# A change to a kernel

A Trainium2 kernel in Tile for eight cores. Each change is traced through the code before it is run; then its result is given, and at the end why.

## The inputs

From the reference program:

~~~python
D_MODEL = 1024
BATCH = 1
SEQ = 512
DEPTH = 1
CHUNK = 64
MIX_WIDTH = D_MODEL
CONV_W = MIX_WIDTH // 2
LRU_W = MIX_WIDTH - CONV_W
N_CONV_HEADS = 8
N_LRU_HEADS = 8
CONV_HD = CONV_W // N_CONV_HEADS
LRU_HD = LRU_W // N_LRU_HEADS
SHORT_CONV_K = 3
LRU_CONV_K = 4
LRU_C = 8.0
N_IN = 3 * CONV_W + 2 * LRU_W
PEER_HEADS = 8
PEER_TOPK = 16
N_KEYS = 128
N_EXPERTS = N_KEYS * N_KEYS
PEER_DK = 128
PEER_DK_HALF = PEER_DK // 2
PEER_BLOCK = 128
EPS = 1e-6
kernel_name = "hybrid_conv_rglru_peer_adaln_block"
_drawn_inputs = setup_float32
def setup_float32(seed: int = 0) -> dict:
    key = jax.random.key(0)
    ks = jax.random.split(key, 24)
    f32 = jnp.float32
    L = DEPTH
    def nrm(k, shape, scale):
        return jax.random.normal(k, shape, f32) * scale
    a8 = jax.random.uniform(ks[13], (L, N_LRU_HEADS, LRU_HD), f32, 0.9, 0.999)
    a_base = a8 ** (1.0 / LRU_C)
    lru_lambda = jnp.log(a_base) - jnp.log1p(-a_base)
    return {
        "x": nrm(ks[0], (BATCH, SEQ, D_MODEL), 1.0),
        "c": nrm(ks[1], (BATCH, D_MODEL), 1.0),
        "w_ada": nrm(ks[2], (L, D_MODEL, 6 * D_MODEL), 0.5 * D_MODEL ** -0.5),
        "b_ada": nrm(ks[3], (L, 6 * D_MODEL), 0.02),
        "norm1_g": 1.0 + nrm(ks[4], (L, D_MODEL), 0.02),
        "w_in": nrm(ks[5], (L, D_MODEL, N_IN), D_MODEL ** -0.5),
        "conv_a_w": nrm(ks[6], (L, SHORT_CONV_K, CONV_W), SHORT_CONV_K ** -0.5),
        "conv_b_w": nrm(ks[7], (L, LRU_CONV_K, LRU_W), LRU_CONV_K ** -0.5),
        "conv_b_b": nrm(ks[8], (L, LRU_W), 0.02),
        "w_r": nrm(ks[9], (L, N_LRU_HEADS, LRU_HD, LRU_HD), LRU_HD ** -0.5),
        "b_r": nrm(ks[10], (L, N_LRU_HEADS, LRU_HD), 0.02),
        "w_i": nrm(ks[11], (L, N_LRU_HEADS, LRU_HD, LRU_HD), LRU_HD ** -0.5),
        "b_i": nrm(ks[12], (L, N_LRU_HEADS, LRU_HD), 0.02),
        "lru_lambda": lru_lambda,
        "gn_a": 1.0 + nrm(ks[14], (L, CONV_W), 0.02),
        "gn_b": 1.0 + nrm(ks[15], (L, LRU_W), 0.02),
        "w_out": nrm(ks[16], (L, MIX_WIDTH, D_MODEL), MIX_WIDTH ** -0.5),
        "norm2_g": 1.0 + nrm(ks[17], (L, D_MODEL), 0.02),
        "w_q": nrm(ks[18], (L, D_MODEL, PEER_HEADS * PEER_DK), D_MODEL ** -0.5),
        "sub_keys": nrm(ks[19], (L, PEER_HEADS, 2, N_KEYS, PEER_DK_HALF), PEER_DK_HALF ** -0.5),
        "expert_u": nrm(ks[20], (L, N_EXPERTS, D_MODEL), D_MODEL ** -0.5),
        "expert_v": nrm(ks[21], (L, N_EXPERTS, D_MODEL), PEER_HEADS ** -0.5),
        "final_g": 1.0 + nrm(ks[22], (D_MODEL,), 0.02),
    }
def setup_float32(seed=0):
    import zlib
    import numpy as np
    out = dict(_drawn_inputs(seed))
    spreads = {}
    factors = {'norm1_g': 5.495,
     'conv_b_b': 3.281,
     'b_r': 53.912,
     'b_i': 48.931,
     'gn_a': 22.112,
     'gn_b': 53.321,
     'norm2_g': 29.417,
     'final_g': 22.299}
    for name, (base, spread) in spreads.items():
        noise = np.random.default_rng([zlib.crc32(name.encode()), seed]).standard_normal(out[name].shape)
        drawn = base * np.exp(spread * noise) if base else spread * noise
        out[name] = __import__('jax').numpy.asarray(drawn.astype(out[name].dtype))
    for name, factor in factors.items():
        out[name] = (out[name] * factor).astype(out[name].dtype)
    return out
def setup_inputs():
    return {k: jnp.asarray(v).astype(jnp.bfloat16) for k, v in setup_float32(0).items()}
~~~

## The kernel

This version passes the check below. Parts that the changes do not touch are left out, as marked.

~~~python
from concourse import mybir
import concourse.bass as bass
from concourse.masks import make_identity
ALL = ("core_a", "core_b", "hbm")
GROUPS = [list(range(8))]
BF = mybir.dt.bfloat16
HF = mybir.dt.float16
F32 = mybir.dt.float32
I32 = mybir.dt.int32
ACT = mybir.ActivationFunctionType
OP = mybir.AluOpType
AX = mybir.AxisListType
EPS = 1e-6
NEG = -3.0e38
def input_shard_spec():
    return {
        "w_ada": (None, None, ALL),
        "b_ada": (None, ALL),
        "conv_a_w": (None, None, ALL),
        "conv_b_w": (None, None, ALL),
        "conv_b_b": (None, ALL),
        "w_r": (None, ALL, None, None),
# ... lines 23 to 29 left out
def kernel(tc, ins, outs):
    nc = tc.nc
    V, S, T, G = nc.vector, nc.scalar, nc.tensor, nc.gpsimd
    def coll(dst, src, stream=None, **kw):
        with tc.collective(replica_groups=GROUPS, shared_outs=[dst], sems=1, stream=stream) as cc:
            (r,) = cc.sems
            inc = cc.remote_dma_broadcast_einops(dst, src, remote_sem=r, **kw)
            cc.wait_inc(r, inc, acquire=[dst])
    pid = nc.sync.partition_id()
    with tc.sbuf_pool(name="const", bufs=1) as cp, \
# ... lines 40 to 42 left out
        def pa(shape, dt):
            return pp.tile(shape, dt, tag="a", bufs=2, name="psa")
        def pb(shape, dt):
            return pp.tile(shape, dt, tag="b", bufs=2, name="psb")
        def pc(shape, dt):
            return pp.tile(shape, dt, tag="c", bufs=4, name="psc")
        def pu2(shape, dt):
            return pp.tile(shape, dt, tag="u", bufs=2, name="psu")
        idf = cp.tile([128, 128], F32, name="idf")
        make_identity(nc, idf[:])
        with tc.sbuf_pool(name="front", bufs=1) as fp:
            crow = fp.tile([9, 128], BF, name="crow")
# ... lines 55 to 57 left out
            rowsA = fp.tile([32, 128], BF, name="rowsA")
            V.memset(rowsA[:], 0.0)
            rowsB = fp.tile([16, 128], BF, name="rowsB")
            wri = fp.tile([128, 2, 64], BF, name="wri")
            cbr = fp.tile([128, 64], BF, name="cbr")
            fgrow = cp.tile([8, 128], BF, name="fgrow")
# ... lines 64 to 80 left out
            def depend(late, early):
                tc.add_manual_dep(late.ins, early.ins.name,
                                  mybir.DependencyInfo(mybir.DependencyClass.Sync, mybir.DependencyReason.DATA), reason="throttle")
            def bulk(out, in_, window=5):
                d = nc.sync.dma_start(out=out, in_=in_)
                for gd in gates_on:
                    depend(d, gd)
                if len(queue) >= window:
                    tc.add_manual_dep(d.ins, queue[-window].ins.name,
                                      mybir.DependencyInfo(mybir.DependencyClass.Sync, mybir.DependencyReason.DATA), reason="throttle")
                queue.append(d)
                return d
            xt = fp.tile([128, 4, 1024], BF, name="xt")
            def loadx(lo):
                for tt in lo:
                    bulk(xt[:, tt, :], ins["x"][0, tt * 128:(tt + 1) * 128, :])
            wada = wp.tile([128, 8, 768], BF, tag="w16", bufs=2, name="wada")
            for k in range(8):
                bulk(wada[:, k, :], ins["w_ada"][0, k * 128:(k + 1) * 128, :])
            win = fp.tile([128, 8, 5, 64], BF, name="win")
            secs = (1, 3, 2, 4, 0)
            def loadw(slot):
                bulk(win[:, :, slot, :], ins["w_in"][0, :, bass.ds(pid * 64 + secs[slot] * 512, 64)].rearrange("(k p) c -> p k c", p=128))
# ... lines 104 to 106 left out
            def uvtile(nm):
                return wp.tile([128, 1024], BF, tag="uv", bufs=16, name=nm)
            us = []
            xown = fp.tile([128, 2, 256], BF, name="xown")
            def loadu(n, win_=5):
                for i in range(len(us), n):
                    u = uvtile("u")
                    bulk(u[:], ins["expert_u"][0, i * 128:(i + 1) * 128, :], win_)
                    us.append(u)
            keys = fp.tile([128, 4, 2, 2, 64], BF, name="keys")
            wq = wp.tile([128, 8, 1024], BF, tag="w16", bufs=2, name="wq")
            def loadug(lo, hi, gate):
                for i in range(lo, hi):
                    u = uvtile("u")
                    depend(bulk(u[:], ins["expert_u"][0, i * 128:(i + 1) * 128, :], 3), gate)
                    us.append(u)
            def loadwq(lo, hi, gate):
                for k in range(lo, hi):
                    d = bulk(wq[:, k, :], ins["w_q"][0, k * 128:(k + 1) * 128, :], 3)
                    depend(d, gate)
            idh = cp.tile([128, 128], HF, name="idh")
            idb = cp.tile([128, 128], BF, name="idb")
            epst = cp.tile([128, 1], F32, name="epst")
            V.memset(epst[:], EPS)
            dum = cp.tile([128, 1], F32, name="dum")
            def preload(fn):
                S.activation(dum[:], epst[:], fn)
            preload(ACT.Tanh)
            ones = cp.tile([128, 256], BF, name="ones")
            V.memset(ones[:], 1.0)
            qpad = cp.tile([128, 8, 2, 64], HF, name="qpad")
            V.memset(qpad[:], 0.0)
            cin = fp.tile([128, 515], HF, name="cin")
            L = slice(64, 128)
            C = slice(0, 64)
            V.memset(cin[L, 0:3], 0.0)
            cina = fp.tile([128, 514], HF, name="cina")
# ... lines 144 to 146 left out
            id2 = cp.tile([128, 64], BF, name="id2")
            id4 = cp.tile([128, 32], F32, name="id4")
            pair = cp.tile([128, 4, 32], F32, name="pair")
# ... lines 150 to 153 left out
            def warm(n, tag="u"):
                pw = (pc if tag == "c" else pu2)([128, 256], F32)
                for _ in range(2 * n):
                    T.matmul(pw[:], ones[:, 0:128], ones[:], start=True, stop=True)
# ... lines 158 to 160 left out
            ch = fp.tile([128, 8], F32, name="ch")
            V.tensor_scalar(ch[:], cT[:, 0:8], 0.5, None, OP.mult)
            cth = fp.tile([128, 8], F32, name="cth")
            S.activation(cth[:], cT[:, 0:8], ACT.Tanh, scale=0.5)
            lam = fp.tile([128, 1], F32, name="lam")[L, :]
            V.tensor_copy(lam, cT[L, 8:9])
            sm = fp.tile([128, 10], F32, name="sm")
            V.tensor_scalar(sm[L, 0:1], lam, -1.0, None, OP.mult)
            V.tensor_tensor(sm[L, 1:2], sm[L, 0:1], lam, OP.max)
            cact = fp.tile([128, 8], HF, name="cact")
# ... lines 171 to 175 left out
            mhalf = cp.tile([128, 1], F32, name="mhalf")
# ... lines 177 to 179 left out
            par = cp.tile([128, 32], F32, name="par")
# ... lines 181 to 189 left out
            cbh = fp.tile([128, 1], BF, name="cbh")
# ... lines 191 to 194 left out
            hb = fp.tile([128, 2], F32, name="hb")
            V.tensor_tensor(hb[L, :], hbp[L, :], par[L, 15:17], OP.add)
            V.tensor_scalar(hb[L, :], hb[L, :], 0.5, None, OP.mult)
            wg = fp.tile([128, 4, 2, 64], HF, name="wg")
            dg = fp.tile([128, 4, 64], HF, name="dg")
            da = fp.tile([128, 3, 64], HF, name="da")
            for t in range(4):
                V.tensor_scalar(wg[L, t, :, :], wri[L, :, :], par[L, 17 + t:18 + t], None, OP.mult)
            ss = fp.tile([128, 4], F32, name="ss")
            xn = xt[:].bitcast(HF)
            rs = fp.tile([128, 4], F32, name="rs")
            xnT = fp.tile([128, 8, 512], HF, name="xnT")
            def xsq(tt, eng):
                junk = fp.tile([128, 1024], BF, tag="junk", bufs=2, name="junk")
                if eng is S:
                    S.activation(junk[:], xt[:, tt, :], ACT.Square, accum_out=ss[:, tt:tt + 1])
                else:
                    V.scalar_tensor_tensor(junk[:], xt[:, tt, :], 1.0, xt[:, tt, :], OP.mult, OP.mult, accum_out=ss[:, tt:tt + 1])
            def xscale(tt, r):
                V.tensor_scalar(xn[:, tt, :], xt[:, tt, :], r, None, OP.mult)
            def xtr(tt):
                pt = pc([128, 8, 128], HF)
                for dt in range(8):
                    T.transpose(pt[:, dt, :], xn[:, tt, dt * 128:(dt + 1) * 128], idh[:])
                return pt
            def xev(tt, pt, eng):
                if eng is S:
                    S.activation(xnT[:, :, tt * 128:(tt + 1) * 128], pt[:], ACT.Copy)
                else:
                    V.tensor_copy(xnT[:, :, tt * 128:(tt + 1) * 128], pt[:])
# ... lines 225 to 229 left out
            adaown = fp.tile([128, 6], F32, name="adaown")
            gada = V.tensor_tensor(adaown[:], ps[:], par[:, 0:6], OP.add)
            ada = cp.tile([128, 8, 6], F32, name="ada")
# ... lines 233 to 235 left out
            par2 = cp.tile([128, 16], F32, name="par2")
# ... lines 237 to 252 left out
            wout = wp.tile([128, 8, 1024], BF, tag="w16", bufs=2, name="wout")
# ... lines 254 to 268 left out
            UT = wp.tile([128, 8, 2048], BF, name="UT")
            ucount = [0]
            pend = []
            def ut(tag=None, mid=None):
                i = ucount[0]
                ucount[0] += 1
                pt = (pc if tag == "c" else pu2)([128, 8, 128], BF)
                for dt in range(8):
                    if mid and dt == 6:
                        mid()
                    T.transpose(pt[:, dt, :], us[i][:, dt * 128:(dt + 1) * 128], idb[:])
                pend.append((i, pt))
            def uc(eng):
                i, pt = pend.pop(0)
                if eng is S:
                    S.activation(UT[:, :, i * 128:(i + 1) * 128], pt[:], ACT.Copy)
                else:
                    V.tensor_copy(UT[:, :, i * 128:(i + 1) * 128], pt[:])
            rlast = [None]
            def rsqrt(nm, src, scale, n):
                w = fp.tile([128, 2, n], F32, tag="rw" + nm, bufs=1, name="rw" + nm)
                V.tensor_scalar(w[:, 0, :], src, scale, EPS, OP.mult, OP.add)
                rlast[0] = G.tensor_tensor(w[:, 1, :], w[:, 0, :], mhalf[:].to_broadcast([128, n]), OP.pow)
                return w[:, 1, :]
            act = wp.tile([128, 16, 8, 4, 16], BF, name="act")
            umm = []
            ust = {}
            def uone(h, i):
                n = i % 2
                if n == 0:
                    ust[0] = pc([128, 2, 256], F32)
                pu = ust[0]
                while ucount[0] < min(16, i + 3):
                    ut()
                    uc(S)
                for dt in range(8):
                    mm = T.matmul(pu[:, n, :], UT[:, dt, i * 128:(i + 1) * 128], H[:, h, :, dt, :], start=(dt == 0), stop=(dt == 7))
                umm.append(mm)
                if n == 1:
                    S.activation(act[:, i - 1:i + 1, :, 2 * h:2 * h + 2, :].rearrange("p i r t q -> p i r (t q)"),
                                 pu[:].rearrange("p i (r t) -> p i r t", r=8), ACT.Gelu)
            def uphase(h, lo, hi):
                for i in range(2 * lo, 2 * hi):
                    uone(h, i)
            A1 = cp.tile([128, 8], F32, name="A1")
            V.scalar_tensor_tensor(A1[:], sc1, 1.0, par[:, 6:14], OP.add, OP.mult)
            sh1h = cp.tile([128, 8], HF, name="sh1h")
            wins = fp.tile([128, 8, 5, 64], HF, name="wins")
            V.tensor_copy(sh1h[:], sh1)
            A2 = cp.tile([128, 8], F32, name="A2")
            V.scalar_tensor_tensor(A2[:], sc2, 1.0, par2[:, 0:8], OP.add, OP.mult)
            def wscale(lo):
                for k in range(8):
                    if lo and k in (1, 4, 7):
                        S.activation(wins[:, k, lo:lo + 2, :], win[:, k, lo:lo + 2, :], ACT.Copy, scale=A1[:, k:k + 1])
                    else:
                        V.tensor_scalar(wins[:, k, lo:lo + 2, :], win[:, k, lo:lo + 2, :], A1[:, k:k + 1], None, OP.mult)
            zbp = pa([128, 4], F32)
            def zbias(c, m, w):
                for k in range(8):
                    T.matmul(zbp[0:m, c:c + 1], w(k), sh1h[:, k:k + 1], start=(k == 0), stop=(k == 7))
            zbias(0, 128, lambda k: win[:, k, 0:2, :].rearrange("p a b -> p (a b)"))
            warm(3)
            xev(0, pt0, S)
            wscale(0)
            zb = fp.tile([128, 4], F32, name="zb")
            xev(1, pt1, V)
            V.tensor_copy(zb[:, 0:1], zbp[:, 0:1])
            for t in range(4):
                V.tensor_scalar(dg[L, t, :], idf[L, 64:128], par[L, 17 + t:18 + t], None, OP.mult)
            wscale(2)
            for k in range(8):
                gw = G.tensor_scalar(wins[:, k, 4, :], win[:, k, 4, :], A1[:, k:k + 1], None, OP.mult)
            HS = (slice(0, 256), slice(256, 512))
            def ft(nm, dt=F32, shape=(128, 512)):
                return fp.tile(list(shape), dt, name=nm)
            Z = slice(0, 256)
            av, th, tr, ti, gr, gp, gt, iu, m2, gc = (ft(nm, F32, (128, 256)) for nm in ("av", "th", "tr", "ti", "gr", "gp", "gt", "iu", "m2", "gc"))
            hs, Y = ft("hs"), ft("Y")
            z3s = gc
            yr = ft("yr", HF)
            yn = ft("yn", HF)
            g1b = ft("g1b", F32, (128, 256))
            def zmm(h, lo):
                z = pc([128, 256], F32)
                for k in range(8):
                    T.matmul(z[:], wins[:, k, lo:lo + 2, :].rearrange("p a b -> p (a b)"), xnT[:, k, HS[h]], start=(k == 0), stop=(k == 7))
                return z
            def gates_mm(h):
                ri = pc([128, 2, 256], F32)
                for w in range(2):
                    for t in range(4):
                        T.matmul(ri[L, w, :], wg[L, t, w, :], cin[L, 256 * h + t:256 * h + t + 256], start=(t == 0), stop=(t == 3))
                xp = pa([128, 256], F32)
                for t in range(4):
                    T.matmul(xp[L, :], dg[L, t, :], cin[L, 256 * h + t:256 * h + t + 256], start=(t == 0), stop=False)
                T.matmul(xp[L, :], cbr[64:65, :], ones[64:65, :], start=False, stop=True)
                return ri, xp
            def ga_tr(h, ri):
                S.activation(tr[L, Z], ri[L, 0, :], ACT.Tanh, scale=0.5, bias=hb[L, 0:1])
                S.activation(ti[L, Z], ri[L, 1, :], ACT.Tanh, scale=0.5, bias=hb[L, 1:2])
            def ga_av(h):
                S.activation(av[L, Z], tr[L, Z], ACT.Exp, scale=sn, bias=sn)
                S.activation(th[L, Z], tr[L, Z], ACT.Tanh, scale=sp, bias=sp)
            def ga_gt(h):
                S.activation(gt[L, Z], gp[L, Z], ACT.Tanh, scale=0.7978845608028654 * 0.044715)
            def gate_dve(h, xp):
                V.scalar_tensor_tensor(iu[L, Z], ti[L, Z], 1.0, xp[L, :], OP.add, OP.mult)
                V.tensor_tensor(m2[L, Z], av[L, Z], av[L, Z], OP.mult)
                V.scalar_tensor_tensor(m2[L, Z], m2[L, Z], 1.0, th[L, Z], OP.add, OP.mult)
            def ev_cin(h, z1):
                V.tensor_scalar(cin[L, 3 + 256 * h:259 + 256 * h], z1[L, :], zb[L, 0:1], None, OP.add)
            def ev_gc(h, z1):
                S.activation(gc[C, Z], z1[C, :], ACT.Identity, bias=zb[C, 0:1])
            def ev_gr(h, z2):
                V.tensor_scalar(gr[L, Z], z2[L, :], zb[L, 1:2], None, OP.add)
            def ev_sq(h, z2):
                S.activation(gp[L, Z], z2[L, :], ACT.Square, bias=zb[L, 1:2])
            def ev_gp(h):
                V.scalar_tensor_tensor(gp[L, Z], gp[L, Z], 1.0 / 0.044715, gr[L, Z], OP.add, OP.mult)
            def ev_cina(h, z2):
                V.scalar_tensor_tensor(cina[C, 2 + 256 * h:258 + 256 * h], z2[C, :], zb[C, 1:2], gc[C, Z], OP.add, OP.mult)
            def zcmm(h):
                zc = pc([64, 2, 256], F32)
                for k in range(8):
                    T.matmul(zc[:, 0, :], wins[:, k, 4, :], xnT[:, k, HS[h]], start=(k == 0), stop=(k == 7))
                for t in range(3):
                    T.matmul(zc[:, 1, :], da[C, t, :], cina[C, 256 * h + t:256 * h + t + 256], start=(t == 0), stop=(t == 2))
                return zc
            def ev_gt(h):
                return V.scalar_tensor_tensor(gt[L, Z], gt[L, Z], 1.0, gr[L, Z], OP.add, OP.mult)
            def msqrt(h):
                S.activation(m2[L, Z], m2[L, Z], ACT.Sqrt, scale=0.25)
            def ev_z3(h, zc):
                S.activation(z3s[C, Z], zc[:, 0, :], ACT.Identity, bias=zb[C, 2:3])
            def lru_a(h):
                V.tensor_tensor(iu[L, Z], iu[L, Z], m2[L, Z], OP.mult)
            def lru_s(h):
                V.tensor_tensor_scan(hs[L, HS[h]], av[L, Z], iu[L, Z], 0.0 if h == 0 else hs[L, 255:256], OP.mult, OP.add)
            def lru_b(h, zc):
                V.tensor_tensor(Y[C, HS[h]], zc[:, 1, :], z3s[C, Z], OP.mult)
                V.scalar_tensor_tensor(Y[L, HS[h]], hs[L, HS[h]], 0.5, gt[L, Z], OP.mult, OP.mult)
            def ynorm_a(h):
                yt = pa([128, 256], F32)
                for t in range(2):
                    tt = h * 2 + t
                    T.transpose(yt[:, t * 128:(t + 1) * 128], Y[:, tt * 128:(tt + 1) * 128], idf[:])
                return yt
            def ynorm_s(h, yt):
                ysq = fp.tile([128, 256], F32, tag="ysq", bufs=2, name="ysq")
                S.activation(ysq[:], yt[:], ACT.Square)
                return ysq
            def ynorm_r(h, ysq):
                ys = fp.tile([128, 4], F32, tag="ys", bufs=2, name="ys")
                V.tensor_reduce(out=ys[:], in_=ysq[:].rearrange("p (a b) -> p a b", b=64), axis=AX.X, op=OP.add)
                if h == 0:
                    return rsqrt("y", ys[:], 1.0 / 64, 4)
                S.activation(ys[:], ys[:], ACT.Sqrt, scale=1.0 / 64, bias=epst[:])
                return ys[:]
            def ynorm_b(h, yt, rv):
                if h:
                    V.reciprocal(rv, rv)
                g = V.tensor_tensor(yn[:, HS[h]].rearrange("p (a b) -> p a b", b=64), yt[:].rearrange("p (a b) -> p a b", b=64),
                                    rv.unsqueeze(2).to_broadcast([128, 4, 64]), OP.mult)
                coll(yr[:, HS[h]], yn[:, HS[h]], stream="pf"[h], rearrange="R (S p) f -> S (R p) f", sizes=dict(S=8))
                return g
            x1 = ft("x1", F32, (128, 2, 256))
            h2s = [cp.tile([128, 8, 32], HF, name="h2_%d" % h) for h in range(2)]
            H = wp.tile([128, 2, 8, 8, 32], HF, name="H")
            x1F = cp.tile([128, 4, 128], F32, name="x1F")
            def yback(h):
                yT = pa([128, 2, 8, 16], HF)
                for t in range(2):
                    tt = h * 2 + t
                    T.transpose(yT[:, t, :, :].rearrange("p r q -> p (r q)"), yr[:, tt * 128:(tt + 1) * 128], idh[:])
                yTs = fp.tile([128, 8, 2, 16], HF, name="yTs%d" % h)
                V.tensor_tensor(yTs[:].rearrange("p r t q -> p t r q"), yT[:],
                                par2[:, 8:16].unsqueeze(1).unsqueeze(3).to_broadcast([128, 2, 8, 16]), OP.mult)
                return yTs
            def mix_mm(h, yTs):
                po = pc([128, 256], F32)
                for r in range(8):
                    for qd in range(4):
                        T.matmul(po[qd * 32:(qd + 1) * 32, :], yTs[:, r, :, :].rearrange("p t q -> p (t q)"),
                                 wout[:, r, qd * 256:(qd + 1) * 256], start=(r == 0), stop=(r == 7), skip_group_check=True,
                                 tile_position=(0, qd * 32))
                return po
            def mix_x(h, po):
                V.tensor_tensor(x1[:, h, :], po[:], g1b[:], OP.mult)
                V.tensor_tensor(x1[:, h, :], x1[:, h, :], xown[:, h, :], OP.add)
            def mix_s(h):
                s2 = fp.tile([128, 1], F32, name="s2_%d" % h)
                jk2 = fp.tile([128, 256], BF, tag="jk2", bufs=1, name="jk2")
                S.activation(jk2[:], x1[:, h, :], ACT.Square, accum_out=s2[:])
                return s2
            def norm2(h, s2):
                sps = pa([128, 1], F32)
                T.matmul(sps[:], pair[:].rearrange("p a b -> p (a b)"), s2[:], start=True, stop=True)
                return sps
            def norm2r(h, sps):
                if h == 0:
                    r2 = fp.tile([128, 1], F32, name="r2")
                    S.activation(r2[:], sps[:], ACT.Sqrt, scale=1.0 / 1024, bias=epst[:])
                    V.reciprocal(r2[:], r2[:])
                    return r2[:]
                return rsqrt("n", sps[:], 1.0 / 1024, 1)
            def norm2b(h, r2):
                xn2 = fp.tile([128, 256], HF, tag="xn2", bufs=2, name="xn2")
                V.tensor_scalar(xn2[:], x1[:, h, :], r2, None, OP.mult)
                return xn2
            def h2_t(h, xn2):
                pT = pa([128, 2, 4, 32], HF)
                for j in range(2):
                    T.transpose(pT[:, j, :, :].rearrange("p a b -> p (a b)"), xn2[:, j * 128:(j + 1) * 128], idh[:])
                return pT
            def h2_e(h, pT):
                hv = fp.tile([128, 4, 2, 32], F32, tag="hv", bufs=1, name="hv")
                V.tensor_tensor(hv[:], pT[:].rearrange("p j a b -> p a j b"),
                                A2[:].rearrange("p (a j) -> p a j", j=2).unsqueeze(3).to_broadcast([128, 4, 2, 32]), OP.mult)
                g = V.tensor_tensor(h2s[h][:], hv[:].rearrange("p a j b -> p (a j) b"), sh2.unsqueeze(2).to_broadcast([128, 8, 32]), OP.add)
                coll(H[:, h, :, :, :].rearrange("p r d t -> p r (d t)"), h2s[h][:].rearrange("p d t -> p (d t)"), stream="pf"[h], repeat="R p f -> S p R f")
                return g
            z1a = zmm(0, 0)
            ev_cin(0, z1a)
            ev_gc(0, z1a)
            z2a = zmm(0, 2)
            zbias(1, 128, lambda k: win[:, k, 2:4, :].rearrange("p a b -> p (a b)"))
            zbias(2, 64, lambda k: win[:, k, 4, :])
            xsq(3, S)
            ri0, xp0 = gates_mm(0)
            xsq(2, V)
            V.tensor_copy(zb[:, 1:2], zbp[:, 1:2])
            V.tensor_copy(zb[0:64, 2:3], zbp[0:64, 2:3])
            ev_sq(0, z2a)
            for t in range(1, 4):
                V.tensor_scalar(da[C, t - 1, :], idf[C, 0:64], par[C, 17 + t:18 + t], None, OP.mult)
            ut()
            rsw = rsqrt("x", ss[:, 2:4], 1.0 / 1024, 2)
            rsgate = rlast[0]
            gpid = nc.gpsimd.partition_id()
            def xown_load(hh):
                for qd in range(4):
                    for t2 in range(2):
                        depend(G.dma_start(out=xown[qd * 32 + t2 * 16:qd * 32 + t2 * 16 + 16, hh, :],
                                    in_=ins["x"][0, bass.ds(gpid * 16 + (hh * 2 + t2) * 128, 16), qd * 256:(qd + 1) * 256]), rsgate)
            xown_load(0)
            ev_gr(0, z2a)
            ev_gp(0)
            ev_cina(0, z2a)
            ga_tr(0, ri0)
            ga_av(0)
            ga_gt(0)
            xscale(2, rsw[:, 0:1])
            xscale(3, rsw[:, 1:2])
            zc0 = zcmm(0)
            pt2 = xtr(2)
            pt3 = xtr(3)
            gate_dve(0, xp0)
            ev_gt(0)
            uc(V)
            xev(2, pt2, V)
            msqrt(0)
            ev_z3(0, zc0)
            xev(3, pt3, S)
            preload(ACT.Tanh)
            ut()
            ut()
            gps = pc([128, 256], F32)
            def g1_mm(j):
                for qd in range(4):
                    T.matmul(gps[qd * 32:(qd + 1) * 32, j * 128:(j + 1) * 128], g1c[:, qd * 2 + j:qd * 2 + j + 1].to_broadcast([128, 32]),
                             idf[:], start=True, stop=True, skip_group_check=True, tile_position=(0, qd * 32))
            g1_mm(0)
            z1b = zmm(1, 0)
            g1_mm(1)
            S.activation(g1b[:], gps[:], ACT.Copy)
            lru_a(0)
            lru_s(0)
            lru_b(0, zc0)
            yt0 = ynorm_a(0)
            z2b = zmm(1, 2)
            uc(V)
            ev_cin(1, z1b)
            ysq0 = ynorm_s(0, yt0)
            ev_gc(1, z1b)
            rv0 = ynorm_r(0, ysq0)
            uc(V)
            ri1, xp1 = gates_mm(1)
            ev_gr(1, z2b)
            ev_sq(1, z2b)
            gy0 = ynorm_b(0, yt0, rv0)
            ev_gp(1)
            ev_cina(1, z2b)
            ga_tr(1, ri1)
            ga_av(1)
            ga_gt(1)
            zc1 = zcmm(1)
            loadug(8, 13, gy0)
            gate_dve(1, xp1)
            rsgate = ev_gt(1)
            xown_load(1)
            yT0 = yback(0)
            msqrt(1)
            ev_z3(1, zc1)
            ut()
            uc(S)
            lru_a(1)
            po0 = mix_mm(0, yT0)
            keyT = cp.tile([128, 8, 128], BF, name="keyT")
            kp = pc([128, 8, 128], BF)
            kv = keys[:].rearrange("n a c h d -> n (a c) (h d)")
            for s in range(8):
                T.transpose(kp[:, s, :], kv[:, s, :], idb[:])
            ut()
            mix_x(0, po0)
            s20 = mix_s(0)
            lru_s(1)
            V.tensor_tensor(Y[C, HS[1]], zc1[:, 1, :], z3s[C, Z], OP.mult)
            nm = []
            ut("c", lambda: nm.append(norm2(0, s20)))
            r20 = norm2r(0, nm[0])
            ut()
            xn20 = norm2b(0, r20)
            uc(S)
            V.scalar_tensor_tensor(Y[L, HS[1]], hs[L, HS[1]], 0.5, gt[L, Z], OP.mult, OP.mult)
            pT0 = h2_t(0, xn20)
            ut("c")
            yt1 = ynorm_a(1)
            gh0 = h2_e(0, pT0)
            uc(S)
            ysq1 = ynorm_s(1, yt1)
            ut()
            rv1 = ynorm_r(1, ysq1)
            ut("c")
            uc(V)
            uc(S)
            ut("c")
            gy1 = ynorm_b(1, yt1, rv1)
            loadwq(0, 8, gy1)
            uc(V)
            S.activation(keyT[:], kp[:], ACT.Copy)
            preload(ACT.Gelu)
            uone(0, 0)
            uc(V)
            ut()
            uc(V)
            uc(S)
            yT1 = yback(1)
            uone(0, 1)
            po1 = mix_mm(1, yT1)
            mix_x(1, po1)
            s21 = mix_s(1)
            ut()
            uone(0, 2)
            uc(V)
            sps1 = norm2(1, s21)
            r21 = norm2r(1, sps1)
            uone(0, 3)
            xn21 = norm2b(1, r21)
            pT1 = h2_t(1, xn21)
            gh1 = h2_e(1, pT1)
            loadug(13, 16, gh1)
            uone(0, 4)
            blk = cp.tile([128, 8, 16], F32, name="blk")
            oneh8 = cp.tile([8, 8, 16], F32, name="oneh8")
            gFs = cp.tile([128, 2, 128], F32, name="gFs")
            g2row = cp.tile([8, 128], F32, name="g2row")
            fgr = cp.tile([8, 128], F32, name="fgr")
            iotan = cp.tile([128, 128], I32, name="iotan")
            G.iota(iotan[:], pattern=[[1, 128]], base=0, channel_multiplier=0)
            iotab = cp.tile([128, 128], BF, name="iotab")
            iotax = cp.tile([128, 16, 64], BF, name="iotax")
            G.tensor_copy(iotax[:], iotan[:, 0:16].unsqueeze(2).to_broadcast([128, 16, 64]))
            code = cp.tile([128, 54], I32, name="code")
            G.iota(code[:, 0:16], pattern=[[1, 16]], base=0, channel_multiplier=0)
            G.iota(code[:, 16:24], pattern=[[1, 8]], base=16, channel_multiplier=0)
            G.iota(code[:, 24:34], pattern=[[16, 2], [1, 5]], base=32, channel_multiplier=0)
            G.iota(code[:, 34:46], pattern=[[16, 4], [1, 3]], base=64, channel_multiplier=0)
            G.iota(code[:, 46:54], pattern=[[16, 8]], base=128, channel_multiplier=0)
            selw = cp.tile([128, 240], BF, name="selw")
            G.memset(selw[:], 0.0)
            mask2 = cp.tile([128, 2], BF, name="mask2")
            G.memset(mask2[:], 0.0)
            G.memset(mask2[0:64, 0:1], 1.0)
            G.memset(mask2[64:128, 1:2], 1.0)
            qps = [pa([128, 8, 64], F32) for _ in range(2)]
            for k in range(8):
                for hh in range(2):
                    for h in range(2):
                        c0 = hh * 64 + h * 32
                        T.matmul(qps[hh][c0:c0 + 32, :, :].rearrange("p a b -> p (a b)"), h2s[h][:, k, :], wq[:, k, hh * 512:(hh + 1) * 512],
                                 start=(k == 0), stop=(k == 7), skip_group_check=True, tile_position=(0, c0))
            V.tensor_copy(iotab[:], iotan[:])
            V.tensor_copy(qpad[0:64, :, 0, :], qps[0][0:64, :, :])
            S.activation(qpad[64:128, :, 1, :], qps[1][64:128, :, :], ACT.Copy)
            uone(0, 5)
            qTs = [pa([128, 4, 128], HF) for _ in range(2)]
            for s in range(8):
                T.transpose(qTs[s // 4][:, s % 4, :], qpad[:, s, :, :].rearrange("p a b -> p (a b)"), idh[:])
            qbd = cp.tile([128, 8, 128], HF, name="qbd")
            V.tensor_copy(qbd[:, 0:4, :], qTs[0][:])
            V.tensor_copy(qbd[:, 4:8, :], qTs[1][:])
            uone(0, 6)
        with tc.sbuf_pool(name="back", bufs=1, reuse_waits="tile") as bp:
            vs = []
            vdma = []
            for i in range(16):
                v = uvtile("v")
                d = nc.sync.dma_start(out=v[:], in_=ins["expert_v"][0, i * 128:(i + 1) * 128, :])
                if i == 0:
                    depend(d, umm[0])
                vs.append(v)
                vdma.append(d)
            pk = bp.tile([128, 8, 128], F32, name="pk")
            for half in range(2):
                sc = pa([128, 4, 128], F32)
                for s4 in range(4):
                    s = half * 4 + s4
                    T.matmul(sc[:, s4, :], qbd[:, s, :], keyT[:, s, :], start=True, stop=True)
                V.scalar_tensor_tensor(pk[:, half * 4:half * 4 + 4, :].bitcast(I32), sc[:].bitcast(I32), ~0x7F,
                                       iotan[:].unsqueeze(1).to_broadcast([128, 4, 128]), OP.bitwise_and, OP.bitwise_or)
            top = bp.tile([128, 8, 16], F32, name="top")
            def topk(dst, src, shape, tag, segs):
                for s0 in range(0, segs, 2):
                    tmp = {}
                    for s in (s0, s0 + 1):
                        V.max(dst[:, s, 0:8], src[:, s, :])
                    for s in (s0, s0 + 1):
                        tmp[s] = bp.tile(shape, F32, tag=tag, bufs=2, name=tag)
                        V.match_replace(tmp[s][:], dst[:, s, 0:8], src[:, s, :], NEG)
                    for s in (s0, s0 + 1):
                        V.max(dst[:, s, 8:16], tmp[s][:])
            topk(top, pk, [128, 128], "pk2", 8)
            tv = bp.tile([128, 4, 2, 16], F32, name="tv")
            V.tensor_scalar(tv[:].bitcast(I32).rearrange("p a b c -> p (a b c)"), top[:].bitcast(I32).rearrange("p a b -> p (a b)"), ~0x7F, None, OP.bitwise_and)
            tii = bp.tile([128, 128], I32, name="tii")
            V.tensor_scalar(tii[:], top[:].bitcast(I32).rearrange("p a b -> p (a b)"), 0x7F, None, OP.bitwise_and)
            tib = bp.tile([128, 4, 2, 16], BF, name="tib")
            V.tensor_copy(tib[:].rearrange("p a b c -> p (a b c)"), tii[:])
            tibt = bp.tile([128, 16, 128], BF, tag="oa", bufs=2, name="tibt")
            tibx = tibt[:].rearrange("p a b -> p (a b)").rearrange("p (w r s) -> p w r s", w=2, r=16)
            cand = bp.tile([128, 4, 54], F32, name="cand")
            va, vb = tv[:, :, 0, :], tv[:, :, 1, :]
            V.tensor_tensor(cand[:, :, 0:16], vb, va[:, :, 0:1].to_broadcast([128, 4, 16]), OP.add)
            V.tensor_tensor(cand[:, :, 16:24], vb[:, :, 0:8], va[:, :, 1:2].to_broadcast([128, 4, 8]), OP.add)
            V.tensor_tensor(cand[:, :, 24:34].rearrange("p a (r q) -> p a r q", q=5), vb[:, :, 0:5].unsqueeze(2).to_broadcast([128, 4, 2, 5]),
                            va[:, :, 2:4].unsqueeze(3).to_broadcast([128, 4, 2, 5]), OP.add)
            V.tensor_tensor(cand[:, :, 34:46].rearrange("p a (r q) -> p a r q", q=3), vb[:, :, 0:3].unsqueeze(2).to_broadcast([128, 4, 4, 3]),
                            va[:, :, 4:8].unsqueeze(3).to_broadcast([128, 4, 4, 3]), OP.add)
            V.tensor_tensor(cand[:, :, 46:54], va[:, :, 8:16], vb[:, :, 0:1].to_broadcast([128, 4, 8]), OP.add)
            cpk = bp.tile([128, 4, 54], F32, name="cpk")
            V.scalar_tensor_tensor(cpk[:].bitcast(I32), cand[:].bitcast(I32), ~0xFF,
                                   code[:].unsqueeze(1).to_broadcast([128, 4, 54]), OP.bitwise_and, OP.bitwise_or)
            best = bp.tile([128, 4, 16], F32, name="best")
            topk(best, cpk, [128, 54], "cpk2", 4)
            bi = best[:].bitcast(I32).rearrange("p a b -> p (a b)")
            bv = bp.tile([128, 4, 16], F32, name="bv")
            V.tensor_scalar(bv[:].bitcast(I32).rearrange("p a b -> p (a b)"), bi, ~0xFF, None, OP.bitwise_and)
            be = bp.tile([128, 4, 16], F32, name="be")
            V.tensor_tensor(be[:], bv[:], bv[:, :, 0:1].to_broadcast([128, 4, 16]), OP.subtract)
            uone(0, 7)
            uone(0, 8)
            uone(0, 9)
            uone(0, 10)
            uone(0, 11)
            uone(0, 12)
            for w in range(1):
                S.activation(tibx[:, w, :, :].rearrange("p r (a s) -> p a r s", a=4),
                             tib[:, :, w, :].unsqueeze(3).to_broadcast([128, 4, 16, 16]), ACT.Copy)
            uone(0, 13)
            for w in range(1, 2):
                S.activation(tibx[:, w, :, :].rearrange("p r (a s) -> p a r s", a=4),
                             tib[:, :, w, :].unsqueeze(3).to_broadcast([128, 4, 16, 16]), ACT.Copy)
            S.activation(be[:], be[:], ACT.Exp)
            val = bp.tile([128, 3, 64], BF, name="val")
            rq = bp.tile([128, 2, 64], I32, name="rq")
            V.tensor_scalar(rq[:, 0, :], bi, 4, 15, OP.logical_shift_right, OP.bitwise_and)
            V.tensor_scalar(rq[:, 1, :], bi, 15, None, OP.bitwise_and)
            rqb = bp.tile([128, 2, 64], BF, name="rqb")
            V.tensor_copy(rqb[:], rq[:])
            oht = bp.tile([128, 16, 128], BF, tag="ob", bufs=2, name="oht")
            ohv = oht[:].rearrange("p a b -> p (a b)").rearrange("p (w r s) -> p w r s", w=2, r=16)
            ohs = [ohv[:, w, :, :] for w in range(2)]
            for w in range(2):
                V.tensor_tensor(ohs[w], rqb[:, w, :].unsqueeze(1).to_broadcast([128, 16, 64]), iotax[:], OP.is_equal)
            for w in range(2):
                V.tensor_tensor(ohs[w], ohs[w], tibx[:, w, :, :], OP.mult)
            with nc.allow_low_precision("one-hot sums are exact"):
                for w in range(2):
                    for n in (8, 4, 2):
                        V.tensor_tensor(ohs[w][:, 0:n, :], ohs[w][:, 0:n, :], ohs[w][:, n:2 * n, :], OP.add)
                    V.tensor_tensor(val[:, w, :], ohs[w][:, 0, :], ohs[w][:, 1, :], OP.add)
            bs = bp.tile([128, 4], F32, name="bs")
            V.tensor_reduce(out=bs[:], in_=be[:], axis=AX.X, op=OP.add)
            V.reciprocal(bs[:], bs[:])
            V.tensor_tensor(val[:, 2, :].rearrange("p (a b) -> p a b", a=4), be[:], bs[:].unsqueeze(2).to_broadcast([128, 4, 16]), OP.mult)
            vpad = bp.tile([128, 3, 2, 64], BF, name="vpad")
            for w in range(3):
                V.tensor_tensor(vpad[:, w, :, :], val[:, w, :].unsqueeze(1).to_broadcast([128, 2, 64]),
                                mask2[:].unsqueeze(2).to_broadcast([128, 2, 64]), OP.mult)
            uphase(0, 7, 8)
            uphase(1, 0, 2)
            uone(1, 4)
            sp3 = pa([128, 3, 64], F32)
            for w in range(3):
                T.matmul(sp3[:, w, :], vpad[:, w, :, :].rearrange("p a b -> p (a b)"), id2[:], start=True, stop=True)
            sel = bp.tile([128, 3, 64], F32, name="sel")
            V.tensor_copy(sel[:], sp3[:])
            selb = bp.tile([128, 64], BF, name="selb")
            V.tensor_copy(selb[:], sel[:, 1, :])
            GGs = [None] * 4
            gst = {}
            def onehots(tt):
                oa = bp.tile([128, 16, 128], BF, tag="oa", bufs=2, name="oa")
                ob = bp.tile([128, 16, 128], BF, tag="ob", bufs=2, name="ob")
                gs = bp.tile([128, 8, 16, 16], BF, tag="gs", bufs=2, name="gs")
                gst[tt] = (oa, ob, gs)
                for q8 in range(2):
                    t0 = tt * 16 + q8 * 8
                    if not (tt == 0 and q8 == 0):
                        G.tensor_tensor(ob[:, q8 * 8:(q8 + 1) * 8, :], iotab[:].unsqueeze(1).to_broadcast([128, 8, 128]),
                                        selb[:, t0:t0 + 8].unsqueeze(2).to_broadcast([128, 8, 128]), OP.subtract)
            def gates(tt, q4):
                oa, ob, gs = gst[tt]
                if tt == 0 and q4 < 2:
                    for p in range(q4 * 4, q4 * 4 + 4):
                        V.tensor_scalar(ob[:, p, :], iotab[:], sel[:, 1, p:p + 1], None, OP.is_equal)
                elif q4 % 2 == 0:
                    o8 = ob[:, q4 * 4:q4 * 4 + 8, :]
                    V.tensor_scalar(o8, o8, 0.0, None, OP.is_equal)
                pg = pu2([128, 4, 128], F32)
                for q in range(4):
                    p = q4 * 4 + q
                    t = tt * 16 + p
                    V.tensor_scalar(oa[:, p, :], iotab[:], sel[:, 0, t:t + 1], sel[:, 2, t:t + 1], OP.is_equal, OP.mult)
                    T.matmul(pg[:, q, :], ob[:, p, :], oa[:, p, :], start=True, stop=True)
                dst = gs[:, :, :, q4 * 4:(q4 + 1) * 4].rearrange("p s i q -> p q (s i)")
                S.activation(dst, pg[:], ACT.Copy)
                if q4 == 3:
                    GG = bp.tile([128, 8, 16, 16], BF, tag="GG", bufs=2, name="GG")
                    coll(GG[:].rearrange("p r i q -> p r (i q)"), gs[:].rearrange("p r i q -> p r (i q)"), rearrange="R p S f -> S p R f")
                    GGs[tt] = GG
            onehots(0)
            uone(1, 5)
            uone(1, 6)
# ... lines 814 to 828 left out
            T.transpose(fps[:], g2c, idf[:])
            S.activation(g2row[:], fps[:], ACT.Copy)
            g2h = cp.tile([8, 128], BF, name="g2h")
            S.activation(g2h[:], fps[:], ACT.Copy)
            g2d = nc.dram_tensor("g2d", [8, 128], BF)
            g2w = nc.sync.dma_start(out=g2d[:, :], in_=g2h[:])
            g2b = bp.tile([128, 1024], BF, name="g2b")
            depend(nc.sync.dma_start(out=g2b[:], in_=g2d[:, :].flatten().unsqueeze(0).to_broadcast([128, 1024])), g2w)
            S.activation(fgr[:], fgrow[:], ACT.Copy)
            uone(1, 13)
            gF = pc([128, 2, 128], F32)
            T.matmul(gF[:, 0, :], oneh8[:].rearrange("a b c -> a (b c)"), g2row[:], start=True, stop=True)
            T.matmul(gF[:, 1, :], oneh8[:].rearrange("a b c -> a (b c)"), fgr[:], start=True, stop=True)
            S.activation(gFs[:], gF[:], ACT.Copy)
            for h in range(2):
                for j in range(8):
# ... lines 845 to 854 left out
            def mkcoef(tt):
                coef = bp.tile([128, 16, 8, 16], BF, tag="coef", bufs=2, name="coef")
                V.tensor_tensor(coef[:], act[:, :, :, tt, :], GGs[tt][:].rearrange("p r i q -> p i r q"), OP.mult)
                return coef
            prts = {}
            fst = {}
            def fin_x(tt):
                pf = pa([128, 128], F32)
                T.matmul(pf[:], idf[:], x1F[:, tt, :], start=True, stop=False, skip_group_check=True)
                fst[tt] = pf
            def fin_a(tt):
# ... lines 866 to 874 left out
                else:
                    xf = bp.tile([128, 128], F32, tag="xf", bufs=2, name="xf")
                    V.tensor_tensor(xf[:], pf[:], gFs[:, 0, :], OP.mult)
                    V.tensor_tensor(xf[:], xf[:], x1F[:, tt, :], OP.add)
                jk = bp.tile([128, 128], F32, tag="jk", bufs=2, name="jk")
                sf = bp.tile([128, 1], F32, tag="sf", bufs=2, name="sf")
                fo = S.activation(jk[:], xf[:], ACT.Square, accum_out=sf[:])
                fst[tt] = (xf, sf, fo)
            def fin_b(tt):
# ... lines 884 to 886 left out
                rf = bp.tile([128, 1], F32, tag="rf", bufs=2, name="rf")
                S.activation(rf[:], pr[:], ACT.Sqrt, scale=1.0 / 1024, bias=epst[:])
                V.reciprocal(rf[:], rf[:])
                of = bp.tile([128, 128], BF, tag="of", bufs=2, name="of")
                fo = V.scalar_tensor_tensor(of[:], xf[:], rf[:], gFs[:, 1, :], OP.mult, OP.mult)
                og = bp.tile([128, 1024], BF, tag="og", bufs=2, name="og")
# ... lines 893 to 896 left out
            def fin_o(tt):
                return nc.sync.dma_start(out=outs[0][0, tt * 128:(tt + 1) * 128, :], in_=ogs[tt][:])
            def send(part, pv, hf):
                c = slice(hf * 512, hf * 512 + 512)
                (V.tensor_copy if hf == 0 else (lambda o, i_: S.activation(o, i_, ACT.Copy)))(part[:, c], pv[hf][:])
            def mmv(dst, coef, i, c0, c1):
                T.matmul(dst, coef[:, i, :, :].rearrange("p r q -> p (r q)"), vs[i][:, c0:c1], start=(i == 0), stop=(i == 15))
            coef = mkcoef(0)
            for tt in range(3):
                pv = [pc([128, 512], F32) for _ in range(2)]
                part = bp.tile([128, 1024], BF, tag="part", bufs=2, name="part")
                prt = bp.tile([128, 1024], BF, tag="prt", bufs=2, name="prt")
# ... lines 909 to 928 left out
            part = bp.tile([128, 1024], BF, tag="part", bufs=2, name="part")
            prt = bp.tile([128, 1024], BF, tag="prt", bufs=2, name="prt")
# ... lines 931 to 947 left out
~~~

## The check

Each version is built for the chip and then run in the instruction-level simulator with its race detector on. The run must end, and the outputs must be finite and agree with the reference within bounds. A version can fail by a data race, a semaphore race, a deadlock, NaN or inf, wrong values, a read of memory that it has not written, or a refusal by the build. The simulator fills memory that was never written with NaN and refuses most reads of bytes that still belong to an earlier tile. Tile gives a tile its slot at its first write; tiles of one tag take their slots in the order in which the code first writes them, while other ready work may be reordered; a deadlock over slots is found when the kernel is built.

## Change 1, to the kernel above

~~~diff
--- before.py
+++ after.py
@@ -525,13 +525,11 @@
             pt3 = xtr(3)
             gate_dve(0, xp0)
             ev_gt(0)
-            uc(V)
             xev(2, pt2, V)
             msqrt(0)
             ev_z3(0, zc0)
             xev(3, pt3, S)
             preload(ACT.Tanh)
-            ut()
             ut()
             gps = pc([128, 256], F32)
             def g1_mm(j):
@@ -540,18 +538,20 @@
                              idf[:], start=True, stop=True, skip_group_check=True, tile_position=(0, qd * 32))
             g1_mm(0)
             z1b = zmm(1, 0)
-            g1_mm(1)
-            S.activation(g1b[:], gps[:], ACT.Copy)
             lru_a(0)
             lru_s(0)
             lru_b(0, zc0)
+            uc(V)
             yt0 = ynorm_a(0)
             z2b = zmm(1, 2)
-            uc(V)
+            g1_mm(1)
             ev_cin(1, z1b)
             ysq0 = ynorm_s(0, yt0)
             ev_gc(1, z1b)
+            uc(S)
+            S.activation(g1b[:], gps[:], ACT.Copy)
             rv0 = ynorm_r(0, ysq0)
+            ut()
             uc(V)
             ri1, xp1 = gates_mm(1)
             ev_gr(1, z2b)
@@ -591,8 +591,8 @@
             xn20 = norm2b(0, r20)
             uc(S)
             V.scalar_tensor_tensor(Y[L, HS[1]], hs[L, HS[1]], 0.5, gt[L, Z], OP.mult, OP.mult)
+            ut("c")
             pT0 = h2_t(0, xn20)
-            ut("c")
             yt1 = ynorm_a(1)
             gh0 = h2_e(0, pT0)
             uc(S)
@@ -603,6 +603,7 @@
             uc(V)
             uc(S)
             ut("c")
+            ut()
             gy1 = ynorm_b(1, yt1, rv1)
             loadwq(0, 8, gy1)
             uc(V)
@@ -610,7 +611,6 @@
             preload(ACT.Gelu)
             uone(0, 0)
             uc(V)
-            ut()
             uc(V)
             uc(S)
             yT1 = yback(1)
~~~

### Trace

1. Hunks in order.
   - Hunk 1 drops `uc(V)` before `xev(2, pt2, V)` and one of the two `ut()` before `gps` (tag "u", 2 slots; list `pend`).
   - Hunk 2 moves `g1_mm(1)` behind `zmm(1, 2)`, moves the copy to `g1b` behind a new `uc(S)`, moves a `uc(V)` ahead of `ynorm_a(0)`, and adds a `ut()` before the later `uc(V)`.
   - Hunk 3 puts `ut("c")` before `h2_t(0, xn20)` (tags "c" and "a").
   - Hunks 4 and 5 move a `ut()` from after `uone(0, 0)` to before `ynorm_b(1, ...)`.

2. Does `pend.pop(0)` ever meet an empty list or the wrong tile? Old opening: ut0, uc0, ut1, ut2, uc1, uc2. New: ut0 (after `da`), ut1, uc(V)0, uc(S)1, ut2, uc(V)2. Both reach `gates_mm(1)` with `ucount` 3 and `pend` empty. After that: ut3, uc3, ut4, ut("c")5, ut6, uc(S)4, ut("c")7, uc(S)5, ut8, ut("c")9, uc(V)6, uc(S)7, ut("c")10, ut11, uc(V)8, then uc(V)9, uc(V)10, uc(S)11. The later `ut()` is 12, with its `uc(V)` after `uone(0, 2)`. Every pop has an entry and totals stay at 13.

3. Tag "u" holds two slots. Tiles 0 and 1 fill both at once; ut2 is first written after uc0 and uc1, so it finds one free. Next come 3, then 4 and 6 together, 3 being already copied. Tile 8 waits for 4, whose `uc(S)` precedes it. Tile 11 waits for 6, whose `uc(V)` precedes `ut("c")`10. At most {8, 11} are live. Each release stands before the write needing it, and uc0 on VectorE waits only for ut0, while `lru_b` ahead of it needs `zc0`, `gt`, `z3s`, `hs`, none fed by ut2.

4. Tag "c" holds four slots. At `gps` the live tile is `zc0`: `pt2` and `pt3` are copied by `xev`, and `ri0` by `ga_tr(0, ri0)`. Then `z1b` makes three live. `lru_b(0, zc0)` frees `zc0` before `z2b`, so `gps`, `z1b`, `z2b` are live. Could `gps`, now held longer, block `ri1`? No: even with `gps` still live there are four, and `z1b` is read out by `ev_cin(1, z1b)` and `ev_gc(1, z1b)`, with `S.activation(g1b[:], gps[:], ACT.Copy)` standing before `gates_mm(1)`.
   The later stretch: `kp`, 5, 7 at hunk 3, since `zc1` was last read by `V.tensor_tensor(Y[C, HS[1]], ...)` and `po0` by `mix_x`. Then `kp`, 7, 9, then `kp`, 9, 10; `pu` comes after `keyT` is copied from `kp`. Three at most.

5. Does splitting `g1_mm(0)` from `g1_mm(1)` spoil `gps`? It is 256 fp32, 1 KiB, in one bank. `g1_mm(1)` has `start=True`, which clears written-bits over its bank and quadrants; the Trainium skill's PSUM page says bits are cleared, not data. Columns 0:128 were finished with `stop=True` and nothing adds to them later. `zmm` groups use other tiles, hence other banks. The copy reads all 256 columns after both halves.

6. Who reads `g1b`? Only `mix_x`, first as `mix_x(0, po0)`, after `yback(0)`; the copy still precedes it in program order, so the dependency is recorded.

7. Tag "a": `pT0` and then `yt1` keep their order; the inserted `ut("c")` takes no "a" tile. `norm2(0, s20)` still runs in the `mid` of tile 5, the call with the lambda. `h2_t` reads `xn20`, written earlier by `norm2b`.

8. Is `us[11]` present at its earlier use? `loadug(8, 13, gy0)` appends indices 8 to 12 earlier in the code. Its DMA waits on `gy0` and on earlier `queue` entries; the loads gated on `gy1` are issued later by `loadwq(0, 8, gy1)`. So transpose 11 does not wait on `gy1`, and no cycle closes.

9. `UT` coverage: `uone(0, 0)` and `uone(0, 1)` read blocks 0 and 1, copied in hunk 2. Its inner `while ucount[0] < min(16, i + 3)` first fires at i = 11 with `pend` empty, since tile 12 was popped by `uc(V)` after `uone(0, 2)`.

10. New operands: `uc(S)` is an ACT Copy from PSUM into bf16 SBUF, a form already used and legal for ScalarE. Shapes and space are unchanged.

11. The riskiest new occupancy is "u" tiles 0 and 1 both held across `z1b` and `lru_b`; it is closed by `uc(V)` and `uc(S)` standing before the new `ut()`. The split accumulation in `gps` is harmless. Forecast: it passes.

Verdict before the run: it passes the check (chance of passing: 94 in 100).

### Result

The version passed the check.

## Why change 1 passed

A near version read memory that it had not written, or went out of bounds:

~~~text
concourse.bass_interp.WorkerFailure: Worker process crashed during simulation: 1 (exit code 1), 2 (exit code 1), 3 (exit code 1), 4 (exit code 1), 5 (exit code 1), 6 (exit code 1), 7 (exit code 1), 8 (exit code 1)
Worker 1 raised RuntimeError: Attempt to read data for sbuf tensor UT_385 (id: 59) accessed memory that's uninitialized
(The other workers' errors are in this exception's `raised`, and on stderr.)
~~~

From that version to this one:

~~~diff
--- before.py
+++ after.py
@@ -549,4 +549,5 @@
             ysq0 = ynorm_s(0, yt0)
             ev_gc(1, z1b)
+            uc(S)
             S.activation(g1b[:], gps[:], ACT.Copy)
             rv0 = ynorm_r(0, ysq0)
~~~

The change could most easily have broken through the pairing of `ut()` and `uc()`. `uc` takes no tile number. It runs `i, pt = pend.pop(0)` and copies whatever is oldest into block i of `UT`, so the number of pops must match the number of pushes. The passing version has 13 of each before the inner loop of `uone` first fires. At i = 11, 12 and 13 that loop runs `ut()` then `uc(S)` with `pend` empty beforehand, so blocks 13, 14 and 15 are each copied at once.

The near version lacks only the `uc(S)` after `ev_gc(1, z1b)`. The first `uc(V)` there still pops 0, but the next pops 1, not 2, and every later pop is one behind. The explicit calls end at block 11. The loop's three pops then copy 12, 13 and 14. Each block is still written ahead of its own matmuls until the end: `ucount` is 16, nothing pops tile 15, and `uone(0, 15)` in `uphase(0, 7, 8)` reads columns 1920 to 2047 of `UT`, which no line has written. The message names `UT` but no instruction; by the printed lines block 15 is the only block of `UT` that is read without having been written. The rule comes from the code: each `ut` needs a `uc` before its block is read.

On a chip. No chip run of this version is shown, and a pass in the simulator leaves that open.

The trace in hindsight. The forecast was right. Step 2 decided it: 13 pushes and 13 pops, every pop matched, which is the balance the near version loses. Step 9 carried this to the loop with `pend` empty at i = 11, though it stopped short of tracing blocks 13 to 15 to the last read. Step 8 rests partly on left-out lines, since the loads of `us` 0 to 7 are not printed. The result settles steps 3 and 4 for this build: the slots of tags "u" and "c" fit without a deadlock. Step 11 ranked slot occupancy first, while the near run shows that a missing pop is what breaks.

To carry over. When a change moves or drops `ut` and `uc` calls that share a first-in first-out list, count pushes and pops to the last block read, because one missing pop shifts every later copy and may leave only the final block unwritten.
